# A change to a kernel

A Trainium2 kernel in raw Bass. Each change is traced through the code before it is run; then its result is given, and at the end why.

## The inputs

From the reference program:

~~~python
D_MODEL = 1024
BATCH = 1
SEQ = 512
DEPTH = 1
EPS = 1e-6
POOL_WINDOWS = (2, 4, 8, 16)
POOL_GROUPS = 4
POOL_WIDTH = D_MODEL // 2
POOL_GROUP_DIM = POOL_WIDTH // POOL_GROUPS
DN_HEADS = 8
DN_HEAD_DIM = 128
DN_WIDTH = DN_HEADS * DN_HEAD_DIM
CONV_WIDTH = 4
CHUNK = 64
PEER_HEADS = 8
N_KEYS = 128
N_EXPERTS = N_KEYS * N_KEYS
PEER_TOPK = 16
PEER_HALF = 128
PEER_QUERY_DIM = 2 * PEER_HALF
PEER_BLOCK = 64
SPLIT_POINTS = (
    POOL_WIDTH,
    POOL_WIDTH + 3 * DN_WIDTH,
    POOL_WIDTH + 4 * DN_WIDTH,
    POOL_WIDTH + 4 * DN_WIDTH + DN_HEADS,
    POOL_WIDTH + 4 * DN_WIDTH + 2 * DN_HEADS,
    POOL_WIDTH + 4 * DN_WIDTH + 2 * DN_HEADS + D_MODEL,
)
IN_COLS = POOL_WIDTH + 4 * DN_WIDTH + 2 * DN_HEADS + 2 * D_MODEL
HEAD_DIM = 64
NSA_HEADS = 8
NSA_KV_HEADS = 2
SWA_HEADS = 8
SWA_KV_HEADS = 2
CMP_BLOCK = 32
CMP_STRIDE = 16
CMP_HIDDEN = 256
SLC_BLOCK = 64
N_SELECT = 16
NSA_WINDOW = 512
SWA_WINDOW = 128
Q_BLOCK = 128
RMS_EPS = 1e-6
NEG = -1e30
def setup_inputs(seed=0):
    out = dict(first_inputs(seed))
    for name, value in second_inputs(seed + 1).items():
        if name != "x":
            out[name + "_2"] = value
    return out
def setup_inputs(seed=0):
    import zlib
    import numpy as np
    out = dict(_drawn_inputs(seed))
    spreads = {}
    factors = {'b_ada_2': 4.03, 'g_post_2': 2.67, 'pe_cmp_k_2': 64.0, 'pe_cmp_v_2': 8.0}
    for name, (base, spread) in spreads.items():
        noise = np.random.default_rng([zlib.crc32(name.encode()), seed]).standard_normal(out[name].shape)
        drawn = base * np.exp(spread * noise) if base else spread * noise
        out[name] = __import__('jax').numpy.asarray(drawn.astype(out[name].dtype))
    for name, factor in factors.items():
        out[name] = (out[name] * factor).astype(out[name].dtype)
    return out
~~~

## The kernel

This version passes the check below. Parts that the changes do not touch are left out, as marked.

~~~python
import numpy as np
import concourse.bass as bass
from concourse import mybir
from contextlib import ExitStack
D = 1024
S = 512
P = 128
KT = D // P
TT = S // P
HEADS = 8
HD = 128
TOPK = 16
# ... lines 13 to 29 left out
for _n, _w in (("mix_norm_w", KT), ("conv_w", 96), ("pool_scale", 4), ("a_log", 8), ("dt_bias", 8),
               ("dn_norm_w", 1), ("ffn_norm_w", KT), ("final_norm_w", KT), ("c", KT), ("b_ada", 24),
               ("g_pre", KT), ("g_post", KT), ("sinks", 8), ("pe_k", 16), ("pe_v", 16), ("pool_w", 512),
# ... lines 33 to 36 left out
STREAM = {}
_at = 0
for _n, _w in (("w_in", 52), ("pool_up", 4), ("dn_up", 8), ("mix_out", 8), ("query", 16),
               ("ada", 24), ("experts", 256), ("w_in_2", 37), ("v_tok", 4), ("cmp_k1", 4), ("cmp_v1", 4),
               ("o_nsa", 4), ("o_swa", 4), ("w_out", 8)):
    STREAM[_n] = _at
# ... lines 43 to 46 left out
        self.sem, self.names = sem, names
    def done(self, rnd, name):
        return rnd * len(self.names) + self.names.index(name) + 1
def program(nc, x_in, stream, params_in, consts_in, keys_in, out):
# ... lines 51 to 54 left out
    with ExitStack() as ctx:
        def sb(name, cols, dt=f32):
            return ctx.enter_context(nc.sbuf_tensor(name, [P, cols], dt))
        def sem(name):
            return ctx.enter_context(nc.semaphore(name))
# ... lines 60 to 68 left out
        work = sb("work", 31600)
        ps = ctx.enter_context(nc.psum_tensor("ps", [P, 8, 512], f32))
# ... lines 71 to 73 left out
        def param(name):
            a, w = PARAM[name]
            return params[:, a:a + w]
        ident, ones, upper, iota = (const(n) for n in ("ident", "ones", "upper", "iota"))
        def view(base, at, *dims):
            n = int(np.prod(dims))
            assert at + n <= base.shape[1], (at, dims)
            v = base[:, at:at + n]
            if len(dims) == 1:
                return v
            names = "abcd"[:len(dims)]
            return v.rearrange(f"p ({' '.join(names)}) -> p {' '.join(names)}", **dict(zip(names, dims)))
# ... lines 86 to 90 left out
        XT = view(acts, 0, KT, S)
        XN = view(acts, KT * S, KT, S)
        class Region:
            def __init__(self, base, at=0):
                self.base, self.at = base, at
            def take(self, *dims):
                v = view(self.base, self.at, *dims)
# ... lines 98 to 103 left out
        mod, g_eff = sm.take(24), sm.take(KT)
# ... lines 105 to 108 left out
        r1 = Region(work)
# ... lines 110 to 112 left out
        pool_tmp = Region(work, SIDE - 2 * (16 + S)).take(2, 16 + S)
# ... lines 114 to 124 left out
        slots = [Slot(Region(acts)), Slot(Region(work, SIDE))]
        IN_HI = -(-r1.at // 8) * 8
        r2 = Region(work)
# ... lines 128 to 131 left out
        V1, I1, I1F = r2.take(TT, 16, TOPK), r2.take(TT, 16, TOPK), r2.take(TT, 16, TOPK)
        TOP, POS, PF = r2.take(TT, 8, TOPK), r2.take(TT, 8, TOPK), r2.take(2, TT, 8, TOPK)
        SEL, EQ = r2.take(2, TT, 128), r2.take(2, 2048)
        GSUM = r2.take(TT, 8)
        TR = Region(work, 31600 - 1536)
# ... lines 137 to 142 stand in the diff
            return view(t, 0, *dims)
        UH, UL = split_at("up_hi", work_at, 0, GROUP, 1024), split_at("up_lo", work_at, 4096, GROUP, 1024)
        WH, WL = (split_at("act_hi", work_at, 8192, 2, GROUP, S), split_at("act_lo", work_at, 12288, 2, GROUP, S))
        GG = view(work, 16384, 2, 8, GROUP, BLOCK_T)
        XH, XL = split_at("x_hi", work_at, 20480, KT, S), split_at("x_lo", work_at, 24576, KT, S)
        GE = view(work, 28672, 2, S)
# ... lines 149 to 154 left out
        r5 = Region(work)
        QA, ZZ, GT2, KD = r5.take(8, S), r5.take(8, S), r5.take(16, S), r5.take(3, 2, S)
        at2 = r5.at
        SQ1 = view(work, 0, KT, S)
# ... lines 159 to 165 left out
        VT = Region(work, r5.at + KT * S).take(TT, 384)
        CB, HID = r5.take(2, 16, 62), r5.take(2, 2, 62)
        r6 = Region(work, at2)
        SS, PT = r6.take(3, TT, S), view(acts, KT * S, 2, TT, S)
        w_loaded = [sem(f"w_loaded_{s}") for s in range(RING)]
        tile_done = sem("tile_done")
        bank_free = [sem(f"bank_free_{b}") for b in range(4)]
# ... lines 173 to 198 left out
        sc_done, sc_ready, topk_done, cand_ready = (sem(n) for n in (
            "sc_done", "sc_ready", "topk_done", "cand_ready"))
        cand_used, eq_ready, eq_mul, sel_ready = sem("cand_used"), sem("eq_ready"), sem("eq_mul"), sem("sel_ready")
        i1f_ready = sem("i1f_ready")
# ... lines 203 to 208 stand in the diff
        gelu_done, w_done, y_done, acc_done = sem("gelu_done"), sem("w_done"), sem("y_done"), sem("acc_done")
        x_hi, x_lo, split_hi, split_lo, prod_done = (sem(n) for n in ("x_hi", "x_lo", "split_hi", "split_lo", "prod_done"))
        w_hi = sem("w_hi")
        norm_part, xn_hi, xn_lo = sem("norm_part"), sem("xn_hi"), sem("xn_lo")
# ... lines 213 to 237 left out
        def down_tile(g, e):
            return STREAM["experts"] + (e if g == 0 else 8 * g - 4 + e)
# ... lines 240 to 244 left out
        SPLIT_BEFORE = {STREAM["w_in"]: 0, STREAM["dn_up"]: IN_TILES, STREAM["w_in_2"]: IN_TILES + DN_TILES,
                        STREAM["o_nsa"]: IN_TILES + DN_TILES + IN2_TILES}
# ... lines 247 to 250 left out
        def _(sp):
# ... lines 252 to 255 left out
            with sp.Fori(0, loops) as i:
                for s in range(RING):
                    sp.wait_ge(tile_done, i * RING + (s + 1))
                    sp.dma_start(ring[:, s, :], stream[ds(i * RING + (RING + s), 1), :, :]
                                 .rearrange("o p n -> p (o n)")).then_inc(w_loaded[s], 16)
            for n in range(RING * (loops + 1), N_STREAM):
                sp.wait_ge(tile_done, n - RING + 1)
                sp.dma_start(ring[:, n % RING, :], stream[n, :, :]).then_inc(w_loaded[n % RING], 16)
        @block.gpsimd
        def _(pool):
            g_ = nc.gpsimd
            count = [0]
            def link(ins):
                count[0] += 1
                ins.then_inc(g_chain, 1)
                pool.wait_ge(g_chain, count[0])
# ... lines 272 to 274 left out
            for g in range(4):
                pool.wait_ge(bank_free[g], 1)
                src = XA[:, g, :]
                for x in range(g + 1):
                    dst = pool_tmp[:, x % 2, :]
                    link(g_.tensor_tensor(dst[:, 16:], src[:, 16:], src[:, 16 - 2 ** x:16 + S - 2 ** x], ALU.add))
                    src = dst
                link(g_.tensor_tensor(RS16, src[:, 16:32], first[:, g, :], ALU.mult))
                link(g_.tensor_tensor(RS16, RS16, XA[:, g, 16:32], ALU.subtract))
                link(g_.tensor_scalar(src[:, 16:], src[:, 16:], 1.0 / 2 ** (g + 1), None, ALU.mult))
                link(g_.tensor_tensor(XA[:, g, 16:], src[:, 16:], XA[:, g, 16:], ALU.subtract))
                link(g_.tensor_copy(XA[:, g, 16:32], RS16))
# ... lines 287 to 321 left out
            for d in range(KT):
                pool.wait_ge(bank_free[d % 4], (60 + d) // 4 + 1)
                g_.tensor_tensor(XN[:, d, :], GT[:, d, :], GT[:, 8 + d, :], ALU.add).then_inc(merged, 1)
            for h in range(8):
# ... lines 326 to 331 left out
                g_.tensor_tensor(CAND[:, :, 64:112].rearrange("p c (a b) -> p c a b", a=12),
                                 over(a[:, :, 4:16], 3, 4), over(b[:, :, 0:4], 2, 12), ALU.add).then_inc(cand_ready, 1)
# ... lines 334 to 359 left out
            for m in range(124, 129):
                pool.wait_ge(bank_free[m % 4], m // 4 + 1)
# ... lines 362 to 376 left out
            for d in range(KT):
                pool.wait_ge(bank_free[(137 + d) % 4], (137 + d) // 4 + 1)
                g_.tensor_tensor(XN[:, d, :], GT2[:, d, :], GT2[:, 8 + d, :], ALU.add).then_inc(merged, 1)
            pool.wait_ge(dup_done, 64)
        @block.scalar
        def _(act):
            def link(ins):
                a_count[0] += 1
                ins.then_inc(a_chain, 1)
                act.wait_ge(a_chain, a_count[0])
# ... lines 387 to 389 left out
            def tile_high(n0, t, dst, i=None):
                n, later = n0 + t, 0 if i is None else i
                act.wait_ge(w_loaded[n % RING], later * 16 + 16 * (n // RING + 1))
                if t >= 2:
                    act.wait_ge(tile_done, later * 8 + (n - 1))
                nc.scalar.activation(dst[:, t % 2, :], ring[:, n % RING, :], ACT.Copy).then_inc(tile_hi, 1)
            def x_high(k, src, dst):
                nc.scalar.activation(dst[:, k, :], src[:, k, :], ACT.Copy).then_inc(xn_hi, 1)
# ... lines 398 to 402 left out
            for q in range(4):
                act.dma_start(view(acts, q * 2 * S, 2 * S), x_in[:, q * 2 * S:(q + 1) * 2 * S]).then_inc(x_part[q], 16)
# ... lines 405 to 411 left out
            nc.scalar.activation(ea, param("a_log"), ACT.Exp).then_inc(silu_done, 2)
            nc.scalar.activation(BA_HI, param("w_ba"), ACT.Copy).then_inc(ba_hi, 1)
# ... lines 414 to 418 left out
            for m in range(4):
                act.wait_ge(tile_done, m + 1)
                tile_high(0, m + 2, W_HI1)
                take(m, XA[:, m, 16:], ACT.Copy).then_inc(bank_free[m % 4], 1)
            def raw_of(y, i=None):
                later = 0 if i is None else i * 8
                act.wait_ge(tile_done, later + (y + 5))
                tile_high(0, 6 + y, W_HI1, i)
                act.wait_ge(conv_done, later + (y + 1))
                take(4 + y, RAW[:, y % 2, 3:], ACT.Copy).then_inc(bank_free[y % 4], 1)
# ... lines 429 to 442 left out
            for u in range(8):
                act.wait_ge(tile_done, 29 + u)
                tile_high(0, 30 + u, W_HI1)
                take(28 + u, Z[:, u, :], ACT.Silu).then_inc(bank_free[u % 4], 1)
            act.wait_ge(pool_ready, 1)
            for u in range(16):
                act.wait_ge(tile_done, 37 + u)
                if 38 + u < IN_TILES:
                    tile_high(0, 38 + u, W_HI1)
                take(36 + u, GT[:, u, :], ACT.Sigmoid).then_inc(bank_free[u % 4], 1)
            for g in range(4):
                act.wait_ge(pooly_done, g + 1)
                nc.scalar.activation(XA[:, g, 16:], ps[:, 4 + g, :], ACT.Copy,
                                     scale=param("pool_scale")[:, g:g + 1]).then_inc(yt_ready, 1)
# ... lines 457 to 465 left out
            act.wait_ge(tile_done, 56)
# ... lines 467 to 471 left out
            for r in range(HEADS // 2):
# ... lines 473 to 487 left out
                def ktok(p, h, s, b):
                    act.wait_ge(dT[p].sem, dT[p].done(r, "turn"))
                    nc.scalar.activation(four(s.kt), ps[:, b, :], ACT.Copy).then_inc(dA[p].sem, 1)
# ... lines 491 to 497 left out
                def lts(p, h, s, b):
                    act.wait_ge(dT[p].sem, dT[p].done(r, "lt"))
                    nc.scalar.activation(four(s.df), ps[:, b + 1, :], ACT.Copy).then_inc(dA[p].sem, 1)
# ... lines 501 to 506 left out
                for l in range(1, LEVELS):
                    def x(p, h, s, b):
                        act.wait_ge(dT[p].sem, dT[p].done(r, f"x{l}"))
                        nc.scalar.activation(four(s.x), ps[:, b, :], ACT.Copy).then_inc(dA[p].sem, 1)
                    each(x)
                for c in range(TT):
                    def vn(p, h, s, b):
                        act.wait_ge(dT[p].sem, dT[p].done(r, f"v{c}"))
                        nc.scalar.activation(s.vn, ps[:, b + 1, 0:P], ACT.Copy).then_inc(dA[p].sem, 1)
                    each(vn)
                def osq(p, h, s, b):
# ... lines 518 to 521 left out
                    link(last)
# ... lines 523 to 527 left out
            act.dma_start(view(acts, 0, KT * S), x_in).then_inc(x_loaded, 16)
            z_high(3)
            nd = STREAM["dn_up"]
            for t in range(2):
                tile_high(nd, t, W_HID)
            for t in range(DN_TILES):
                act.wait_ge(tile_done, nd + t + 1)
# ... lines 535 to 539 left out
                else:
                    d = t - KT
                    act.wait_ge(bank_free[d % 4], (68 + d) // 4 + 1)
# ... lines 543 to 545 left out
            for hz in range(17):
                if hz < 16:
                    act.wait_ge(tile_done, STREAM["query"] + hz + 1)
                    take(76 + hz, QP[:, hz, :], ACT.Copy).then_inc(bank_free[hz % 4], 1)
                if hz:
# ... lines 551 to 554 left out
                    nc.scalar.activation(SC[:, q % 2, :, :].rearrange("p c t -> p (c t)"), ps[:, 4 + q % 4, :],
                                         ACT.Copy).then_inc(sc_ready, 1)
            act.wait_ge(gd_ready, 1)
            nc.scalar.activation(TOP.rearrange("p c h k -> p (c h k)"), view(CAND_FLAT, 0, 512), ACT.Exp)\
                .then_inc(ge_ready, 1)
            nc.scalar.activation(zero_exp[:, 0:1], ea[:, 0:1], ACT.Copy).then_inc(gate_out, 4)
            nc.scalar.activation(zero_exp[:, 1:2], ea[:, 0:1], ACT.Copy).then_inc(gate_written[0], 16)
            nc.scalar.activation(zero_exp[:, 2:3], ea[:, 0:1], ACT.Copy).then_inc(gate_written[1], 16)
            for n, dst in enumerate((I1T, I2T, GTT)):
                act.wait_ge(turned, n + 1)
                nc.scalar.activation(dst, ps[:, 4 + n, :], ACT.Copy).then_inc(turned_read, 1)
            nc.scalar.activation(XH.rearrange("p k t -> p (k t)"), view(acts, KT * S, KT * S), ACT.Copy)\
                .then_inc(x_hi, 1)
            with act.Fori(0, S // BLOCK_T // 2) as cc:
                for par in range(2):
                    act.wait_ge(gate_written[par], cc * 16 + 16)
                    with act.Fori(0, BLOCK_T // 16) as j:
                        for q in range(4):
                            act.wait_ge(token_mm, cc * (32 * 4) + j * 16 + (par * 64 + 4 * (q + 1) + 16))
                            nc.scalar.activation(
                                GB[:, par, :, ds(j * 16 + 4 * q, 4)],
                                ps[:, 4 + q, :].rearrange("p (t i) -> p i t", t=4), ACT.Copy)\
                                .then_inc(gate_out, 1)
# ... lines 578 to 583 stand in the diff
                act.wait_ge(w_loaded[n % RING], nth((16 * (n // RING + 1), 32), i))
                if freed is not None:
                    act.wait_ge(tile_done, nth((freed + 1, 16), i))
                nc.scalar.activation(dst, ring[:, n % RING, :], ACT.Copy).then_inc(split_hi, 1)
            def high_down(g, e, i=None):
# ... lines 589 to 594 left out
            def acts_of(g, e, i=None):
                act.wait_ge(tile_done, nth((down_tile(g, e) + 1, 16), i))
# ... lines 597 to 603 left out
                nc.scalar.activation(WH[:, g % 2, e, :], GE[:, e % 2, :], ACT.Copy).then_inc(w_hi, 1)
# ... lines 605 to 613 left out
            for e in range(2):
                high_down(0, e)
            for e in range(GROUP):
                if e < 2:
                    high_down(0, e + 2)
# ... lines 619 to 624 stand in the diff
                for g in range(2, 4):
                    step(g, i - 1)
            step(30)
            for e in range(GROUP):
                high_up(31, e)
# ... lines 630 to 637 left out
            n0 = STREAM["w_in_2"]
# ... lines 639 to 643 left out
            for u in range(16):
                act.wait_ge(tile_done, n0 + u + 1)
                tile_high(n0, u + 2, W_HI2)
                take(92 + u, QA[:, u, :] if u < 8 else ZZ[:, u - 8, :], ACT.Copy if u < 8 else ACT.Silu)\
                    .then_inc(bank_free[u % 4], 1)
            with act.Fori(0, 2) as i:
                for u in range(8):
                    act.wait_ge(tile_done, i * 8 + (n0 + 17 + u))
                    tile_high(n0, 18 + u, W_HI2, i)
                    take(108 + u, GT2[:, ds(i * 8 + u, 1), :].rearrange("p o t -> p (o t)"), ACT.Sigmoid)\
                        .then_inc(bank_free[u % 4], 1)
            for u in range(5):
                act.wait_ge(tile_done, n0 + 33 + u)
                tile_high(n0, 34 + u, W_HI2)
                take(124 + u, KK[:, u, :], ACT.Copy).then_inc(bank_free[u % 4], 1)
            for t in range(39, IN2_TILES):
                tile_high(n0, t, W_HI2)
            act.wait_ge(tile_done, STREAM["v_tok"] + 4)
            for c in range(TT):
                nc.scalar.activation(VT[:, c, :], ps[:, 4 + c, 0:384], ACT.Copy)
                nc.scalar.activation(gn[:, c, :], ps[:, 4 + c, 384:408], ACT.Sigmoid).then_inc(v_ready, 1)
            for kv in range(2):
                act.wait_ge(tile_done, STREAM["cmp_k1" if kv == 0 else "cmp_v1"] + 4)
# ... lines 667 to 670 left out
            nc.scalar.activation(KC[:, 0:62], ps[:, 0, 0:62], ACT.Copy)
            nc.scalar.activation(VC[0:NC_CMP, :, :].rearrange("p g d -> p (g d)"), ps[0:NC_CMP, 1, 0:128], ACT.Copy)\
                .then_inc(kc_ready, 1)
            def exps(u):
# ... lines 675 to 677 left out
                if kind == "swa":
                    nc.scalar.activation(esink[:, par, :], nm[:, par, :], ACT.Exp, bias=param("sinks")[:, h:h + 1])
# ... lines 680 to 685 left out
            def copies(u):
# ... lines 687 to 690 left out
                for x, (kt, tiles) in enumerate(turns(kind)):
# ... lines 692 to 695 left out
                    nc.scalar.activation(PT[0:m, par, kt, a:b], ps[0:m, 4 + chunk % 2, a:b], ACT.Copy)\
# ... lines 697 to 700 left out
            no = STREAM["o_nsa"]
# ... lines 702 to 713 left out
            for t in range(OUT_TILES):
                act.wait_ge(tile_done, no + t + 1)
# ... lines 716 to 721 left out
                if t >= 8:
                    take(145 + t - 8, ZZ[:, t - 8, :], ACT.Copy).then_inc(bank_free[(145 + t - 8) % 4], 1)
                    act.wait_ge(bank_free[(145 + t - 8) % 4], (145 + t - 8) // 4 + 1)
# ... lines 725 to 727 left out
            act.dma_start(out, view(acts, 0, KT * S)).then_inc(out_written, 16)
            act.wait_ge(out_written, 16)
        @block.vector
        def _(dve):
            v = nc.vector
            count = [0]
            def link(ins):
                count[0] += 1
                ins.then_inc(v_chain, 1)
                dve.wait_ge(v_chain, count[0])
# ... lines 738 to 771 left out
            v.tensor_tensor(BA_LO, param("w_ba"), BA_HI.bitcast(f32), ALU.subtract).then_inc(ba_lo, 1)
            for m in range(4):
                tile_low(0, m + 2, W_HI1)
            with dve.Fori(0, 3) as i:
                for u in range(8):
                    tile_low(0, 6 + u, W_HI1, i)
                    raw, y = RAW[:, u % 2, :], CONV[:, u % 2, :]
                    dve.wait_ge(bank_free[u % 4], i * 2 + (u // 4 + 2))
# ... lines 780 to 790 left out
            for d in range(KT):
                dve.wait_ge(tile_done, 53 + d // 2)
                v.tensor_tensor(GT[:, d, :], GT[:, d, :], ps[:, d % 4, :], ALU.mult).then_inc(bank_free[d % 4], 1)
# ... lines 794 to 809 left out
            for r in range(HEADS // 2):
# ... lines 811 to 816 left out
                def bank(b):
# ... lines 818 to 828 left out
                def vb(p, h, s, b):
                    dve.wait_ge(dT[p].sem, dT[p].done(r, "turn"))
                    v.tensor_tensor(s.vb, bank(b + 1), over(beta[:, :, h], 2, HD), ALU.mult).then_inc(dV[p].sem, 1)
                    v.tensor_tensor(s.gu, over(upper, 1, TT), over(g_log[:, :, h], 2, P), ALU.mult)\
                        .then_inc(dV[p].sem, 1)
                def bkk(p, h, s, b):
                    dve.wait_ge(dT[p].sem, dT[p].done(r, "gram"))
                    dve.wait_ge(dG[p].sem, dG[p].done(r, "mask"))
                    v.tensor_tensor(s.lk, bank(b + 2), s.lk, ALU.mult).then_inc(dV[p].sem, 1)
# ... lines 838 to 845 left out
                def upper_kq(p, h, s, b):
                    dve.wait_ge(dG[p].sem, dG[p].done(r, "etm"))
                    v.tensor_tensor(s.et, bank(b + 3), s.et, ALU.mult).then_inc(dV[p].sem, 1)
# ... lines 849 to 852 left out
                def t1(p, h, s, b):
                    dve.wait_ge(dT[p].sem, dT[p].done(r, "t1"))
                    v.tensor_copy(s.t, bank(b)).then_inc(dV[p].sem, 1)
# ... lines 856 to 872 left out
                for c in range(TT):
                    def r_(p, h, s, b):
                        dve.wait_ge(dT[p].sem, dT[p].done(r, f"pq{c}"))
                        v.scalar_tensor_tensor(s.r, ps[:, b, 0:P], nbeg[:, c, h:h + 1], s.vb[:, c, :],
                                               ALU.mult, ALU.add).then_inc(dV[p].sem, 1)
                    def so(p, h, s, b):
# ... lines 879 to 884 left out
                        if c < TT - 1:
                            dve.wait_ge(dV[p].sem, dV[p].done(r, f"s{c - 1}"))
                            v.scalar_tensor_tensor(s.state, s.state, s.egl[:, c:c + 1], ps[:, b + 1, 2 * P:3 * P],
                                                   ALU.mult, ALU.add).then_inc(dV[p].sem, 1)
                        link(v.tensor_scalar(s.t[:, c, :], ps[:, b, P:2 * P], egc[:, c, h:h + 1], None, ALU.mult))
                        v.tensor_tensor(s.t[:, c, :], s.t[:, c, :], o, ALU.add).then_inc(dV[p].sem, 1)
# ... lines 891 to 893 left out
                def dg(p, h, s, b):
                    dve.wait_ge(dA[p].sem, dA[p].done(r, "oroot"))
                    link(v.reciprocal(s.ors, s.ors))
                    v.tensor_tensor(s.lk, over(ident, 1, TT), over(s.ors, 2, P), ALU.mult).then_inc(dV[p].sem, 1)
                def fin(p, h, s, b):
                    dve.wait_ge(dT[p].sem, dT[p].done(r, "turn_o"))
                    v.scalar_tensor_tensor(Z[:, h, :], ps[:, b + 2, :], param("dn_norm_w"), Z[:, h, :],
# ... lines 901 to 903 left out
            nd = STREAM["dn_up"]
# ... lines 905 to 907 left out
            for d in range(KT):
                dve.wait_ge(tile_done, nd + d + 1)
                v.tensor_tensor(GT[:, 8 + d, :], GT[:, 8 + d, :], ps[:, d % 4, :], ALU.mult)\
                    .then_inc(bank_free[d % 4], 1)
# ... lines 912 to 914 left out
            for d in range(KT):
                if d + 10 < DN_TILES:
                    tile_low(nd, d + 10, W_HID)
                dve.wait_ge(tile_done, STREAM["mix_out"] + d + 1)
                v.tensor_tensor(XT[:, d, :], XT[:, d, :], ps[:, d % 4, :], ALU.add).then_inc(bank_free[d % 4], 1)
            for b in range(4):
                dve.wait_ge(bank_free[b], 19)
            norm(1, XT, XN, param("ffn_norm_w")).then_inc(norm_done, 1)
            i1u, posu = I1.bitcast(u32), POS.bitcast(u32)
            def top16(sources, spare, values, indices, sig):
                for c in range(TT):
                    last = v.max(values[c][:, 0:8], sources[c])
                link(last)
# ... lines 928 to 931 left out
                link(last)
                for c in range(TT):
                    last = v.max(values[c][:, 8:16], spare[c])
                link(last)
# ... lines 936 to 954 left out
            for dst, op, n in zip(bits, (ALU.logical_shift_right,) * 2 + (ALU.bitwise_and,) * 2, (4, 2, 12, 3)):
                last = v.tensor_scalar(dst, flat, n, None, op)
            link(last)
            first, second = (PF[:, z, :, :, :].rearrange("p c h k -> p (c h k)") for z in range(2))
            link(v.scalar_tensor_tensor(first, bits[1], 12.0, bits[0], ALU.subtract, ALU.max))
            link(v.scalar_tensor_tensor(second, first, 4.0, bits[2], ALU.is_lt, ALU.mult))
            link(v.tensor_tensor(second, second, bits[3], ALU.add))
            gtmp = view(CAND_FLAT, 0, TT, 8, TOPK)
# ... lines 963 to 972 left out
            for x in range(8):
                if x < 7:
                    eq(x + 1)
                c, z = divmod(x, 2)
# ... lines 977 to 985 stand in the diff
            v.tensor_tensor(TOP, TOP, over(GSUM, 3, TOPK), ALU.mult).then_inc(gate_ready, 1)
            dve.wait_ge(turned_read, 3)
            with dve.Fori(0, S // 16) as j:
                for u in range(0, 16, 4):
# ... lines 990 to 993 left out
            e0 = STREAM["experts"]
# ... lines 995 to 1013 left out
            def accumulate(g, i=None):
                n = e0 + 8 * g + 8 if g < 31 else e0 + 252
                for d in range(KT):
                    if d < KT - 1:
                        dve.wait_ge(y_done, nth((7 * g + d + 1, 14), i))
                    else:
                        dve.wait_ge(tile_done, nth((n + 4, 16), i))
                    dve.wait_ge(acc_done, nth((8 * g + d + 1, 16), i))
                    v.tensor_tensor(XT[:, d, :], XT[:, d, :], ps[:, 2 + d % 4, :], ALU.add).then_inc(acc_done, 1)
# ... lines 1023 to 1033 left out
            v.tensor_tensor(XL, XN, XH.bitcast(f32), ALU.subtract).then_inc(x_lo, 1)
            for e in range(2):
                low_down(0, e)
            for e in range(GROUP):
                if e < 2:
                    low_down(0, e + 2)
# ... lines 1040 to 1045 stand in the diff
            step(30)
            for e in range(GROUP):
                low_up(31, e)
            accumulate(31)
            dve.wait_ge(acc_done, 8 * 32 + 8)
            norm(2, XT, XT, param("final_norm_w"), final_part)
            dve.wait_ge(final_part, KT)
            link(norm(3, XT, XN, g_eff))
            for k in range(KT):
                v.tensor_scalar(XN[:, k, :], XN[:, k, :], mod[:, k:k + 1], None, ALU.add).then_inc(norm_part, 1)
            n0 = STREAM["w_in_2"]
# ... lines 1057 to 1060 left out
            with dve.Fori(0, 4) as i:
# ... lines 1062 to 1066 left out
            dve.wait_ge(tile_done, STREAM["v_tok"] + 4)
            for kv in range(2):
                for m in range(16):
                    last = v.tensor_scalar(CB[:, kv, m, :].rearrange("p (g n) -> p g n", g=2),
                                           XC[:, kv, :, 2 * m:2 * m + 16 * (NC_CMP - 1) + 1:16],
                                           param("pe_k" if kv == 0 else "pe_v")[:, m:m + 1], None, ALU.add)
                last.then_inc(cb_ready, 1)
            def scale(u):
# ... lines 1075 to 1080 left out
                for i in range(TT):
# ... lines 1082 to 1088 left out
                    last = v.scalar_tensor_tensor(SS[:, par, i, 0:w], bias, slope, ps[:, i, 0:w], ALU.mult, ALU.add)
# ... lines 1090 to 1094 left out
                link(last)
                if kind == "swa":
                    link(v.tensor_scalar(mx[:, par, :], mx[:, par, :], NSA_SCALE, param("sinks")[:, h:h + 1],
# ... lines 1098 to 1101 left out
            def factors(u):
# ... lines 1103 to 1105 left out
                if kind == "swa":
                    link(v.tensor_tensor(den[:, par, :], den[:, par, :], esink[:, par, :], ALU.add))
                    v.reciprocal(fac[:, par, :], den[:, par, :]).then_inc(at_fac, 1)
                    return
                link(v.reciprocal(fac[:, par, :], den[:, par, :]))
                b = ("cmp", "slc", "win").index(kind) * 8 + h
                if kind == "cmp":
                    link(v.tensor_tensor(fac[:, par, :], fac[:, par, :], const("seen"), ALU.mult))
# ... lines 1114 to 1121 left out
            no = STREAM["o_nsa"]
# ... lines 1123 to 1140 left out
            for t in range(8):
                dve.wait_ge(tile_done, no + t + 1)
                for d in (2 * t, 2 * t + 1):
                    v.tensor_tensor(GT2[:, d, :], GT2[:, d, :], ps[:, (129 + d) % 4, :], ALU.mult)\
                        .then_inc(bank_free[(129 + d) % 4], 1)
# ... lines 1146 to 1151 left out
            norm(4, ZZ, ZZ, param("g_post")).then_inc(norm_done, 1)
# ... lines 1153 to 1158 left out
        def _(pe):
            def mm(o, lhsT, rhs, start=True, stop=True):
                return nc.tensor.matmul(o, lhsT, rhs, start=start, stop=stop, skip_group_check=True)
            def weights(n):
                pe.wait_ge(w_loaded[n % RING], 16 * (n // RING + 1))
                return ring[:, n % RING, :]
            def project(n, m, x):
                w = weights(n)
                pe.wait_ge(bank_free[m % 4], m // 4)
                for k in range(KT):
                    last = mm(ps[:, m % 4, :], w[:, k * P:(k + 1) * P], x[:, k, :], k == 0, k == KT - 1)
                last.then_inc(tile_done, 1)
# ... lines 1171 to 1174 left out
            def project_split(n0, t, m, j, wh, x, i=None):
                s = (n0 + t) % RING
                pe.wait_ge(tile_lo, nth((SPLIT_BEFORE[n0] + t + 1, 8), i))
                if m >= 4:
                    pe.wait_ge(bank_free[m % 4], m // 4 if i is None else i * 2 + m // 4)
# ... lines 1180 to 1185 left out
                last.then_inc(tile_done, 1)
            def project_half(n, m, x):
                w = weights(n)
                for o in range(2):
                    pe.wait_ge(bank_free[(m + o) % 4], (m + o) // 4)
# ... lines 1191 to 1193 left out
                last.then_inc(tile_done, 1)
            def project_half_split(n0, t, m, k0):
                s = (n0 + t) % RING
                pe.wait_ge(tile_lo, SPLIT_BEFORE[n0] + t + 1)
                for o in range(2):
                    pe.wait_ge(bank_free[(m + o) % 4], (m + o) // 4)
# ... lines 1200 to 1204 left out
                last.then_inc(tile_done, 1)
            def sum_squares(j, sq):
# ... lines 1207 to 1213 left out
                mm(ps[:, 7, :], ones, RS[:, :]).then_inc(norm_bc, 1)
# ... lines 1215 to 1223 left out
            for g in range(4):
                mm(ps[:, 4 + g, :], param("pool_w")[:, g * P:(g + 1) * P], XA[:, g, 16:]).then_inc(pooly_done, 1)
            pe.wait_ge(yt_ready, 4)
            for u in range(4):
                project_half(STREAM["pool_up"] + u, 52 + 2 * u, XA[:, :, 16:])
# ... lines 1229 to 1237 left out
            mm(ps[:, 5, 0:TT * 8], upper, g_log.rearrange("p c h -> p (c h)")).then_inc(gc_done, 1)
            pe.wait_ge(gc_ready, 1)
            for r in range(HEADS // 2):
# ... lines 1241 to 1243 left out
                def sumsq(p, h, s, b):
                    pe.wait_ge(dA[p].sem, dA[p].done(r, "sq"))
                    for x in range(8):
                        last = mm(ps[:, b, x:x + 1], s.sq[:, x // 4, (x % 4) * P:(x % 4 + 1) * P], ones[:, 0:1])
                    last.then_inc(dT[p].sem, 1)
                def spread(p, h, s, b):
                    pe.wait_ge(dV[p].sem, dV[p].done(r, "rd"))
                    mm(ps[:, b, :], ones, s.sq[:, 0, :])
                    mm(ps[:, b + 1, :], ones, s.sq[:, 1, :]).then_inc(dT[p].sem, 1)
                def four(bank, lhsT, rhs=None):
                    for c in range(TT):
                        o = ps[:, bank, c * P:(c + 1) * P]
                        last = mm(o, lhsT(c), rhs(c)) if rhs else nc.tensor.transpose(o, lhsT(c), ident)
# ... lines 1257 to 1265 left out
                def decay(p, h, s, b):
                    pe.wait_ge(dV[p].sem, dV[p].done(r, "gu"))
                    pe.wait_ge(dA[p].sem, dA[p].done(r, "ktok"))
                    mm(ps[:, b, :], ones, s.gu.rearrange("p c t -> p (c t)")).then_inc(dT[p].sem, 1)
# ... lines 1270 to 1278 left out
                for l in range(1, LEVELS):
# ... lines 1280 to 1283 left out
                    def tx(p, h, s, b):
                        pe.wait_ge(dA[p].sem, dA[p].done(r, f"x{l}"))
                        for c in range(TT):
                            if l < LEVELS - 1:
                                mm(ps[:, b + 2, c * 64:(c + 1) * 64], s.tt[:, c, :], pair_side(s.x[:, c, :], l, 0))
                        for c in range(TT):
                            last = mm(ps[:, b + 3, c * 64:(c + 1) * 64], s.x[:, c, :], pair_side(s.tt[:, c, :], l, 1))
# ... lines 1291 to 1293 left out
                for c in range(TT):
                    def pq(p, h, s, b):
                        pe.wait_ge(dV[p].sem, dV[p].done(r, f"o{c - 1}"))
                        mm(ps[:, b, 0:P], QKV[:, 8 + h, c * P:(c + 1) * P], s.state)
                        mm(ps[:, b, P:2 * P], QKV[:, h, c * P:(c + 1) * P], s.state).then_inc(dT[p].sem, 1)
                    def vnew(p, h, s, b):
                        pe.wait_ge(dV[p].sem, dV[p].done(r, f"r{c}" if c else f"u{LEVELS - 1}"))
                        mm(ps[:, b + 1, 0:P], s.tt[:, c, :], s.r if c else s.vb[:, 0, :]).then_inc(dT[p].sem, 1)
                    def outs(p, h, s, b):
                        pe.wait_ge(dA[p].sem, dA[p].done(r, f"vn{c}"))
                        pe.wait_ge(dG[p].sem, dG[p].done(r, "kdec"))
                        last = mm(ps[:, b + 1, P:2 * P], s.et[:, c, :], s.vn)
                        if c < TT - 1:
                            last = mm(ps[:, b + 1, 2 * P:3 * P], s.kt[:, c, :], s.vn)
# ... lines 1308 to 1316 left out
            for u in range(8):
                project_split(STREAM["dn_up"], u, 60 + u, X_DELTA, W_HID, (Z_HI, Z_LO))
            for u in range(8, 16):
                project_split(STREAM["dn_up"], u, 60 + u, X_MERGED, W_HID, (M_HI1, X_LO))
# ... lines 1321 to 1323 left out
            for hz in range(17):
                if hz < 16:
                    project(STREAM["query"] + hz, 76 + hz, XN)
                if hz:
                    q = hz - 1
                    pe.wait_ge(bank_free[(76 + q) % 4], (76 + q) // 4 + 1)
                    if q >= 4:
                        pe.wait_ge(sc_ready, q - 3)
# ... lines 1332 to 1343 stand in the diff
                    last = nc.tensor.transpose(ps[:, bank, c * P:(c + 1) * P], SEL[:, z, c, :], ident)
                last.then_inc(turned, 1)
            pe.wait_ge(gate_ready, 1)
            for c in range(TT):
# ... lines 1348 to 1354 stand in the diff
                        pe.wait_ge(gated_a, j * 4 + (u // 4 + 1))
# ... lines 1356 to 1362 stand in the diff
                    if g or e >= 2:
                        pe.wait_ge(gelu_done, nth((4 * g + e - 1, 8), i))
                    for k in range(KT):
                        ks = slice(k * P, (k + 1) * P)
                        last = three(ps[:, e % 2, :], DH[:, e % 2, ks], DL[:, e % 2, ks], XH[:, k, :], XL[:, k, :],
                                     k == 0, k == KT - 1)
                    last.then_inc(tile_done, 1)
            def expert_out(g, i=None):
                pe.wait_ge(split_lo, nth((8 * g + SPLIT_U[3] + 1 if g < 31 else 256, 16), i))
                pe.wait_ge(w_done, nth((4 * g + 4, 8), i))
                for d in range(KT):
                    pe.wait_ge(acc_done, nth((8 * g + d + 5, 16), i))
                    dd = slice(d * P, (d + 1) * P)
                    for e in range(GROUP):
                        last = three(ps[:, 2 + d % 4, :], UH[:, e, dd], UL[:, e, dd], WH[:, g % 2, e, :],
                                     WL[:, g % 2, e, :], e == 0, e == GROUP - 1)
                        if d == KT - 1:
                            last.then_inc(tile_done, 1)
# ... lines 1381 to 1386 stand in the diff
                    expert_out(g, i)
            hidden(31)
            expert_out(30)
            expert_out(31)
            for j in (2, 3):
                sum_squares(j, XN)
            n0 = STREAM["w_in_2"]
            for t in range(5):
                project_split(n0, t, 92 + t, X_IN2, W_HI2, (X_HI2, X_LO))
            with pe.Fori(0, 4) as i:
                for u in range(8):
                    project_split(n0, 5 + u, 97 + u, X_IN2, W_HI2, (X_HI2, X_LO), i)
            for j in range(4):
                t, n = 37 + j, STREAM["v_tok"] + j
# ... lines 1401 to 1408 left out
                last.then_inc(tile_done, 1)
            for kv in range(2):
                pe.wait_ge(cb_ready, kv + 1)
                pe.wait_ge(v_ready, 4)
                for m in range(16):
                    w = weights(STREAM["cmp_k1" if kv == 0 else "cmp_v1"] + m // 4)
                    for a in range(2):
                        last = mm(ps[:, 4 + 2 * kv + a, 0:62], w[:, (m % 4) * 256 + a * P:(m % 4) * 256 + (a + 1) * P],
                                  CB[:, kv, m, :], m == 0, m == 15)
                    if m % 4 == 3:
                        last.then_inc(tile_done, 1)
            pe.wait_ge(hid_ready, 2)
            for b in range(4):
                pe.wait_ge(bank_free[b], (129 - b + 3) // 4)
            for half in range(2):
                for a in range(2):
                    mm(ps[half * 64:(half + 1) * 64, 0, 0:62], param("w_cmp_k2")[:, a * 64:(a + 1) * 64],
                       HID[:, 0, a, :], a == 0, a == 1)
            for g in range(2):
                for a in range(2):
                    last = mm(ps[0:NC_CMP, 1, g * 64:(g + 1) * 64], HID[:, 1, a, g * NC_CMP:(g + 1) * NC_CMP],
                              param("w_cmp_v2")[:, a * 64:(a + 1) * 64], a == 0, a == 1)
# ... lines 1431 to 1433 left out
            def scores(u):
# ... lines 1435 to 1437 left out
                p0, t = 64 * (h % 2), h // 2 + (4 if kind == "swa" else 0)
                for i in range(TT):
                    q = QA[p0:p0 + 64, t, i * P:(i + 1) * P]
                    w, k0 = key_cols(kind, i)
                    if kind == "cmp":
                        k = KC[p0:p0 + 64, (h // 4) * NC_CMP:(h // 4 + 1) * NC_CMP]
                    else:
                        k = KD[p0:p0 + 64, ("slc", "win", "swa").index(kind), h // 4, k0:k0 + w]
                    last = mm(ps[:, i, 0:w], q, k)
# ... lines 1447 to 1461 left out
            def values(u):
                kind, h = UNITS[u]
                par, p0, t = u % 2, 64 * (h % 2), h // 2 + (4 if kind == "swa" else 0)
# ... lines 1465 to 1467 left out
                o = ps[p0:p0 + 64, 6 + t % 2, :]
                if kind == "cmp":
                    last = mm(o, VC[0:NC_CMP, h // 4, :], PT[0:NC_CMP, par, 0, :], True, False)
                elif kind == "swa":
                    for i in range(TT):
                        for kt in range(max(0, i - 1), i + 1):
                            v = VT[:, kt, 256 + (h // 4) * 64:256 + (h // 4 + 1) * 64]
                            last = mm(o[:, i * P:(i + 1) * P], v, PT[:, par, kt, i * P:(i + 1) * P],
                                      kt == max(0, i - 1), kt == i)
                else:
                    b = 0 if kind == "slc" else 128
                    for kt in range(TT):
                        v = VT[:, kt, b + (h // 4) * 64:b + (h // 4 + 1) * 64]
                        last = mm(o[:, kt * P:], v, PT[:, par, kt, kt * P:], False, kind == "win" and kt == TT - 1)
# ... lines 1482 to 1531 left out
    one = {k: v[0] for k, v in a.items()}
# ... lines 1533 to 1568 left out
    both = np.stack([one["peer_keys_1"], one["peer_keys_2"]], axis=1)
# ... lines 1570 to 1586 left out
~~~

## The check

Each version is built for the chip and then run in the instruction-level simulator with its race detector on. The run must end, and the outputs must be finite and agree with the reference within bounds. A version can fail by a data race, a semaphore race, a deadlock, NaN or inf, wrong values, a read of memory that it has not written, or a refusal by the build. The simulator fills memory that was never written with NaN and refuses most reads of bytes that still belong to an earlier tile. The race detector takes semaphore waits and drains, with what follows from them, as order. Queue order serves between TensorE's matmuls and transposes, except in the row-tile case below; on another engine it does not order a compute instruction's write after an earlier compute instruction's read, whatever the distance. It also counts as data races, when nothing orders them, two engines on one PSUM bank and 32-partition quadrant, reads included; two matmuls from different row tiles of one tiling mode into one bank and quadrant; and two Pool instructions in which different Q7 cores both read or both write the same 16 partitions, the cores being counted from each operand's start partition. A wait on an engine's compute instruction covers its earlier compute instructions. Most reads of SBUF or PSUM bytes last written under another tensor's name are refused, padding included.

## Change 1, to the kernel above

~~~diff
--- before.py
+++ after.py
@@ -137,6 +137,8 @@
         I1T, I2T, GTT = TR.take(S), TR.take(S), TR.take(S)
         r3 = Region(work)
         ONE_A, ONE_B = r3.take(16, P), r3.take(16, P)
+        ADA_PART = (0, 32)
+        ADA_ROWS = view(work, 0, 16 * P)
         GB = r3.take(2, EXPERTS_A, BLOCK_T)
         def split_at(name, base, at, *dims):
             t = nc.alloc_sbuf_tensor_at(name, [P, int(np.prod(dims))], mybir.dt.float32r, offset=base + 4 * at)
@@ -203,6 +205,7 @@
         gd_ready, ge_ready, gate_ready = sem("gd_ready"), sem("ge_ready"), sem("gate_ready")
         turned, turned_read = sem("turned"), sem("turned_read")
         onehot_a, onehot_b, gated_a = sem("onehot_a"), sem("onehot_b"), sem("gated_a")
+        ada_rows, ada_turned = sem("ada_rows"), sem("ada_turned")
         token_mm, gate_out = sem("token_mm"), sem("gate_out")
         gate_written = [sem(f"gate_written_{p}") for p in range(2)]
         gate_loaded = [sem(f"gate_loaded_{p}") for p in range(2)]
@@ -578,6 +581,11 @@
                     act.wait_ge(gate_out, cc * 32 + (16 * (par + 1) + 4))
                     act.dma_start(gate_dram[ds(cc * 2 + par, 1), :, :, :].rearrange("o p i t -> p (o i t)"),
                                   GB[:, par, :, :].rearrange("p i t -> p (i t)")).then_inc(gate_written[par], 16)
+            act.wait_ge(tile_done, STREAM["ada"] + 24)
+            for p0, n in zip(ADA_PART, (16, 8)):
+                last = nc.scalar.activation(ADA_ROWS[p0:p0 + 1, 0:n * P],
+                                            ps[p0:p0 + 1, 0:n // 4, :].rearrange("p b n -> p (b n)"), ACT.Copy)
+            last.then_inc(ada_rows, 1)
             act.wait_ge(x_lo, 1)
             e0 = STREAM["experts"]
             def high(n, dst, freed, i):
@@ -619,6 +627,7 @@
                 acts_of(0, e)
             for e in range(2):
                 high_down(1, e)
+            act.wait_ge(ada_turned, 1)
             step(0)
             step(1)
             with act.Fori(1, 15) as i:
@@ -977,9 +986,6 @@
                 dve.wait_ge(eq_mul, x + 1)
                 v.tensor_reduce(SEL[:, z, c, :], EQ[:, x % 2, :].rearrange("p (n j) -> p n j", j=16),
                                 AX.X, ALU.add).then_inc(sel_ready, 1)
-            dve.wait_ge(tile_done, STREAM["ada"] + 24)
-            link(v.tensor_tensor(mod, ps[:, 3, 0:24], param("b_ada"), ALU.add))
-            link(v.scalar_tensor_tensor(g_eff, mod[:, 8:16], 1.0, param("g_pre"), ALU.add, ALU.mult))
             dve.wait_ge(ge_ready, 1)
             link(v.tensor_reduce(GSUM, TOP, AX.X, ALU.add))
             link(v.reciprocal(GSUM, GSUM))
@@ -1040,6 +1046,9 @@
                 weigh(0, e)
             for e in range(2):
                 low_down(1, e)
+            dve.wait_ge(ada_turned, 1)
+            link(v.tensor_tensor(mod, ps[:, 6, 0:24], param("b_ada"), ALU.add))
+            link(v.scalar_tensor_tensor(g_eff, mod[:, 8:16], 1.0, param("g_pre"), ALU.add, ALU.mult))
             with dve.Fori(0, 15) as i:
                 for g in range(2):
                     step(g, i)
@@ -1332,12 +1341,6 @@
                     for c in range(TT):
                         last = mm(ps[:, 4 + q % 4, c * P:(c + 1) * P], QP[:, q, c * P:(c + 1) * P], keys[:, q, :])
                     last.then_inc(sc_done, 1)
-            pe.wait_ge(bank_free[3], 23)
-            for u in range(24):
-                w = weights(STREAM["ada"] + u)
-                for k in range(KT):
-                    last = mm(ps[:, 3, u:u + 1], w[:, k * P:(k + 1) * P], param("c")[:, k:k + 1], k == 0, k == KT - 1)
-                last.then_inc(tile_done, 1)
             for z, bank in ((0, 4), (1, 5)):
                 for c in range(TT):
                     pe.wait_ge(sel_ready, 8)
@@ -1348,7 +1351,7 @@
                 last = nc.tensor.transpose(ps[:, 6, c * P:(c + 1) * P], TOP[:, c, :, :].rearrange("p h k -> p (h k)"), ident)
             last.then_inc(turned, 1)
             pe.wait_ge(turned_read, 3)
-            with pe.Fori(0, S // 16) as j:
+            def gate_tokens(j):
                 for u in range(16):
                     if u % 4 == 0:
                         pe.wait_ge(gate_out, j * 4 + (u // 4 + 1))
@@ -1356,7 +1359,18 @@
                         pe.wait_ge(onehot_b, j * 4 + (u // 4 + 1))
                     mm(ps[:, 4 + u // 4, (u % 4) * P:(u % 4 + 1) * P], ONE_B[:, u, :], ONE_A[:, u, :])\
                         .then_inc(token_mm, 1)
-            pe.wait_ge(x_lo, 1)
+            for b in range(4):
+                pe.wait_ge(bank_free[b], 23)
+            for t in range(24):
+                w = weights(STREAM["ada"] + t)
+                p0 = ADA_PART[t // 16]
+                for k in range(KT):
+                    last = mm(ps[p0:p0 + 1, t // 4 % 4, (t % 4) * P:(t % 4 + 1) * P], param("c")[:, k:k + 1],
+                              w[:, k * P:(k + 1) * P], k == 0, k == KT - 1)
+                last.then_inc(tile_done, 1)
+                gate_tokens(t)
+            with pe.Fori(24, S // 16) as j:
+                gate_tokens(j)
             def hidden(g, i=None):
                 for e in range(GROUP):
                     pe.wait_ge(split_lo, nth((8 * (g - 1) + SPLIT_D[e] + 1 if g else e + 1, 16), i))
@@ -1381,6 +1395,11 @@
                     if d < KT - 1:
                         last.then_inc(y_done, 1)
             hidden(0)
+            pe.wait_ge(ada_rows, 1)
+            for t in range(24):
+                p0 = ADA_PART[t // 16]
+                last = mm(ps[:, 6, t:t + 1], ADA_ROWS[p0:p0 + 1, (t % 16) * P:(t % 16 + 1) * P], ones[p0:p0 + 1, 0:1])
+            last.then_inc(ada_turned, 1)
             with pe.Fori(0, 15) as i:
                 for g in range(2):
                     hidden(g + 1, i)
~~~

### Trace

1. Hunks in order.
- H1: adds `ADA_PART = (0, 32)` and `ADA_ROWS = view(work, 0, 16 * P)`, columns 0..2047 of `work`, the same columns as `ONE_A`.
- H2: adds semaphores `ada_rows`, `ada_turned`.
- H3 (ACT): after the gate loop, waits `tile_done >= ada+24`, copies PSUM partition 0 banks 0..3 and partition 32 banks 0..1 into `ADA_ROWS`, increments `ada_rows`.
- H4 (ACT): `act.wait_ge(ada_turned, 1)` before `step(0)`.
- H5 (DVE): removes the wait on `tile_done` and the `mod`/`g_eff` computation from bank 3.
- H6 (DVE): computes them from bank 6 after `ada_turned`.
- H7 (PE): removes the ada matmuls into bank 3 and `bank_free[3] >= 23`.
- H8 (PE): the token loop body becomes `gate_tokens(j)`.
- H9 (PE): drops `pe.wait_ge(x_lo, 1)`, waits `bank_free[b] >= 23`, interleaves 24 ada tiles with `gate_tokens(0..23)`, then `Fori(24, 32)`.
- H10 (PE): after `hidden(0)`, waits `ada_rows`, runs 24 one-row matmuls into `ps[:, 6, t]`, increments `ada_turned`.

2. Stream numbers. The offsets are 52+4+8+8 = 72 for query, 88 for ada and 112 for experts. So `ada+24` = 112. The ada tiles still come after query and before experts on PE, so `tile_done` counts in the same order. Can SP's ring stall against the token loop? The token loop needs `gate_out`, `onehot_*` and `gated_a`, none of which is shown to depend on the ring, so no cycle appears.

3. `bank_free[b] >= 23`. The query tiles are m = 76..91. Bank 0's last is 88, giving 88//4+1 = 23, and bank 3's last is 91, also 23. All four values are reachable and come after ACT's `take` of each bank.

4. H9 indices. t=0 writes partition 0, bank 0, columns 0..127. t=15 writes partition 0, bank 3, columns 384..511. t=16 writes partition 32, bank 0, columns 0..127. t=23 writes partition 32, bank 1, columns 384..511. The shapes are lhsT [128,1], rhs [128,128], output [1,128]. Does `start` on t=1 spoil t=0 in the same bank? The Trainium skill, "PSUM — Partial Sum Buffer", states that the first-matmul flag clears bits and not data. Group t=0 has finished all eight k before t=1 opens. The `gate_tokens` matmuls use banks 4..7, away from these groups.

5. H3 reads. `n // 4` gives banks 0..3 (2048 values) at partition 0 and banks 0..1 (1024 values) at partition 32, exactly what step 4 wrote. `tile_done >= 112` covers t=23 and everything earlier. Start partitions 0 and 32 match between input and output.

6. H3 writes over `ONE_A`. Is PE done reading `ONE_A`? ACT's last token wait is `token_mm >= cc*128 + j*16 + par*64 + 4(q+1) + 16`. The constant 16 suggests a pre-increment in lines left out. With `BLOCK_T` = 64 the last trip is cc=3, par=1, j=3, q=3: 384+48+64+16+16 = 528 = 512+16. That covers the last token matmul, which itself waited for the one-hot writers. The read of `ONE_A` is therefore ordered before the copy.

7. `work` columns 0..4095 are also `UH`: `split_at("up_hi", work_at, 0, GROUP, 1024)`, a tensor under another name. The first `high_up` is expected in `step(0)`, whose body is left out, and H4 puts `ada_turned` before it. That orders PE's reads of `ADA_ROWS` before the `up_hi` writes, and PE reads bytes last written as `work`. This closes as far as the printed lines go.

8. PE overwriting banks 0 and 1 after ACT's read. `hidden(0)` writes `ps[:, e % 2, :]` over all partitions, and it stands before `pe.wait_ge(ada_rows, 1)`. What orders it? For g=0, e=0 it waits `split_lo >= 1`, which follows `low_down(0, 0)`, which must follow ACT's `high_down(0, 0)` through `split_hi`. That instruction is issued on ACT after the two copies. A wait on an engine's compute instruction covers its earlier compute instructions, so the copies are covered. The body of `low_down` is left out, but subtracting the high part needs that wait. Banks 2 and 3 are written in `expert_out(0)`, which comes after the `ada_rows` wait.

9. Removed `pe.wait_ge(x_lo, 1)`. `hidden(0)` reads `XH` and `XL`. `XL` is written on DVE before `low_down(0, 0)`, and `split_lo >= 1` covers it. `XH` was read by that DVE instruction and was written on ACT before `high_down(0, 0)`. Both orders remain.

10. H10 into bank 6. The previous reader is ACT's `GB` copy with q=2, which precedes the `ada_rows` increment, so that wait orders it. During H10 ACT's `acts_of(0, e)` and DVE's `weigh` work on banks 0 and 1 and on SBUF, while `accumulate` uses `2 + d % 4`, banks 2..5. DVE reads bank 6 after `ada_turned`. The value is out[i] = `ADA_ROWS[p0, base+i] * 1`, which is the same layout as before.

11. Row tiles in H10. t=0..15 take lhsT and rhs from partition 0 with one contraction row. t=16..23 take them from partition 32. The Trainium skill, "TensorE: Matmul & The Clock Gate", states that the row of the tile position follows the start partition of the SBUF operands, so t=15 runs on row tile 0 and t=16 on row tile 32. Both have K=1 and 128 output partitions, so they share one tiling mode. Both write `ps[:, 6, ...]`, bank 6, all four quadrants, at columns 15 and 16. Is anything between them? The loop has no wait or drain, and its only increment is `last.then_inc(ada_turned, 1)` after t=23. Queue order does not serve across row tiles. The PSUM page of the Trainium skill states that different row tiles must not reach one bank together and that software must synchronise them. Disjoint columns do not help, since the unit is bank by quadrant. The pair t=15 and t=16 is unordered on every schedule, which is a PSUM bank conflict.

12. Remaining places. A deadlock over H4 or H6 would need H10 to wait on `step(0)`. H10 needs `hidden(0)`, which needs `low_down(0, 0..3)` and `gelu_done` up to 2, all before those waits, and it needs `ada_rows`. No cycle forms. `mod` and `g_eff` are first read at `norm(3, ...)`, well after H6's links. In H9 the outputs at partitions 0 and 32 are column tiles, both from row 0, in different quadrants of banks 0 and 1.

13. Weighing. Counts, name aliasing and the removed waits close in steps 2 to 10, with steps 6 to 8 resting partly on unprinted lines. Operands at partitions 0 and 32 with one-row contraction break no printed hardware rule, so the build is expected to accept them. The fault of step 11 is certain. The run is forecast to stop with a data race on bank 6 at the matmul t=16 of H10.

Verdict before the run: it fails with a data race (chance of passing: 7 in 100).

### Result

The version failed with a data race.

~~~text
PsumBankConflict: PSUM bank conflict (core 0): PE WRITE(ps) and the earlier PE WRITE(ps) both use PSUM bank 6, partitions 0-31, and nothing orders them: the earlier instruction is PE instruction #3843 and engine PE is only synchronized with PE instructions through #3779. PSUM collision: two Tensor Engine matmuls from different row tiles (stationary operands at SBUF partitions 0 and 32, tiling mode 32x128) write the same PSUM bank quadrant (partitions 0-127 and 0-127) without ordering. The PE array runs different row tiles of one tiling mode concurrently; on trn2 this is NRT error 1004 (PSUM_COLLISION) at 4 or more fp32 columns per matmul and silently wrong sums at 1-2 columns.
Prior Instruction I-10410 :  PE Matmult out=[dt.float32@ps_set+3087:[[4096, 128], [1, 1]]] in=[dt.float32@consts_set+128:[[2498, 1], [1, 1]], dt.float32@work_set+1920:[[31600, 1], [1, 128]]] start_tensor_calc=True stop_tensor_calc=True tile_size=(32, 128) tile_position=(0, 0) 
Current Instruction I-10411 :  PE Matmult out=[dt.float32@ps_set+3088:[[4096, 128], [1, 1]]] in=[dt.float32@consts_set+80064:[[2498, 1], [1, 1]], dt.float32@work_set+1011200:[[31600, 1], [1, 128]]] start_tensor_calc=True stop_tensor_calc=True tile_size=(32, 128) tile_position=(32, 0) 
~~~

## Trying a fix

Step 11 found this: I-10410 is t=15 (`ps_set+3087`, tile position (0, 0)) and I-10411 is t=16 (`ps_set+3088`, (32, 0)), both in bank 6. The repair can make the PE wait for t=15; one wait keeps the column layout and needs no other bank.

~~~diff
--- before.py
+++ after.py
@@ -628,5 +628,5 @@
             for e in range(2):
                 high_down(1, e)
-            act.wait_ge(ada_turned, 1)
+            act.wait_ge(ada_turned, 2)
             step(0)
             step(1)
@@ -1047,5 +1047,5 @@
             for e in range(2):
                 low_down(1, e)
-            dve.wait_ge(ada_turned, 1)
+            dve.wait_ge(ada_turned, 2)
             link(v.tensor_tensor(mod, ps[:, 6, 0:24], param("b_ada"), ALU.add))
             link(v.scalar_tensor_tensor(g_eff, mod[:, 8:16], 1.0, param("g_pre"), ALU.add, ALU.mult))
@@ -1399,4 +1399,7 @@
             for t in range(24):
                 p0 = ADA_PART[t // 16]
+                if t == 16:
+                    last.then_inc(ada_turned, 1)
+                    pe.wait_ge(ada_turned, 1)
                 last = mm(ps[:, 6, t:t + 1], ADA_ROWS[p0:p0 + 1, (t % 16) * P:(t % 16 + 1) * P], ones[p0:p0 + 1, 0:1])
             last.then_inc(ada_turned, 1)
~~~

The increment on t=15 and the PE wait put t=0 to t=15 before t=16, the only change of row tile in the loop. The second increment follows the PE wait, and ACT and DVE now need 2, so neither can pass on the first half. No cycle arises, since the wait needs only earlier PE work. The remaining risk is a fault hidden behind this one, in the `up_hi` aliasing or the removed `x_lo` wait, which rest on left-out lines. Chance of passing: 88 in 100.

The patched version passed the check.

The run confirms that ordering t=15 before t=16 clears the report and that no further fault shows in the simulator; the patched version was not run on a chip. The patch cures the fault. It gives up the overlap of the t=16 matmul with t=15 and keeps every other part of the change. The two raised counts were tested only together with the new wait. The printed code shows no other place to mend.

## Why change 1 failed

The rule is in the check and on the PSUM page of the Trainium skill: matmuls from different row tiles of one tiling mode may not write one bank and quadrant without ordering. Queue order does not count, and different columns do not help.

Before the change the ada matmuls contracted over all 128 partitions into bank 3, so row tiles never changed between them.

A chip would be harmed (not run): these matmuls write one column each, where the message reports silently wrong sums.

The trace in hindsight. Step 11 decided it, naming bank 6 and the pair t=15, t=16. Step 12 is false in one detail: `norm(3, XT, XN, g_eff)` is passed `g_eff` and not `mod`, which is first read by the `g_eff` line of H6, behind a `link`, and again by the `tensor_scalar` loop after that norm. The order holds all the same.

Several steps rested on left-out lines, among them step 6 (`BLOCK_T` = 64 inferred, and a pre-increment of 16 on `token_mm`), step 7 (the place of the first `high_up` in `step(0)`), step 8 (the wait inside `low_down`). Step 10 also assumed the banks used by `acts_of` and `weigh`. The patched version leaves that code unchanged and adds only a wait between t=15 and t=16, with the counts to match. These doubts are therefore settled for the simulator, as is the build's acceptance of one-row operands at partitions 0 and 32.

To carry over. When a change makes matmuls with short contraction in one tiling mode take their operands from different start partitions (0, then 32), list the PSUM bank and quadrants each one writes. Where two row tiles would write one bank and quadrant, move one to another bank or quadrant, or put a semaphore wait or a drain between them, whatever the columns.
